# A change to a kernel

A Trainium2 kernel in raw Bass. Each change is traced through the code before it is run; then its result is given, and at the end why.

## The inputs

From the reference program:

~~~python
D_MODEL = 1024
BATCH = 1
SEQ = 512
DEPTH = 1
CTX_LEN = 256
GRID_W = 64
D_SSD = 1024
SSD_HEAD_DIM = 64
SSD_HEADS = D_SSD // SSD_HEAD_DIM
SSD_GROUPS = 4
SSD_HPG = SSD_HEADS // SSD_GROUPS
SSD_STATE = 128
SSD_CONV = 5
SSD_CHUNK = 128
D_CONV = 1024
SC_WIDTH = 3
D_MIX = D_SSD + D_CONV
XBC_DIM = D_SSD + 2 * SSD_GROUPS * SSD_STATE
IN_COLS = D_SSD + XBC_DIM + 2 * SSD_HEADS + 3 * D_CONV
PEER_HEADS = 8
PEER_N_KEYS = 128
PEER_N_EXPERTS = PEER_N_KEYS * PEER_N_KEYS
PEER_TOPK = 16
PEER_QUERY_DIM = 256
PEER_HALF = PEER_QUERY_DIM // 2
PEER_BLOCK = 128
N_MOD = 6
EPS = 1e-6
kernel_name = "hymba_ssd_shortconv_peer_prefix_block"
_drawn_inputs = setup_inputs
def setup_inputs(seed: int = 0) -> dict:
    key = jax.random.key(seed)
    ks = jax.random.split(key, 24)
    nrm = lambda k, shape, s: jax.random.normal(k, shape, jnp.float32) * s
    gain = lambda k, n: 1.0 + nrm(k, (DEPTH, n), 0.05)
    u = jax.random.uniform(ks[10], (DEPTH, 2, SSD_HEADS), jnp.float32)
    dt0 = jnp.exp(u * (np.log(0.1) - np.log(0.001)) + np.log(0.001)).astype(jnp.float32)
    dt_bias = dt0 + jnp.log(-jnp.expm1(-dt0))
    a_log = jnp.log(jax.random.uniform(ks[11], (DEPTH, 2, SSD_HEADS), jnp.float32, 1.0, 16.0))
    return {
        'x': nrm(ks[0], (BATCH, SEQ, D_MODEL), 1.0),
        'c': nrm(ks[1], (BATCH, D_MODEL), 1.0),
        'ctx': nrm(ks[2], (BATCH, CTX_LEN, D_MODEL), 1.0),
        'c_ctx': nrm(ks[3], (D_MODEL,), 1.0),
        'w_ada': nrm(ks[4], (DEPTH, D_MODEL, N_MOD * D_MODEL), 0.5 * D_MODEL ** -0.5),
        'b_ada': nrm(ks[5], (DEPTH, N_MOD * D_MODEL), 0.02),
        'g_pre_mix': gain(ks[6], D_MODEL),
        'g_post_mix': gain(ks[7], D_MODEL),
        'g_pre_ffn': gain(ks[8], D_MODEL),
        'g_post_ffn': gain(ks[9], D_MODEL),
        'w_in': nrm(ks[12], (DEPTH, D_MODEL, IN_COLS), D_MODEL ** -0.5),
        'ssd_conv_w': nrm(ks[13], (DEPTH, SSD_CONV, XBC_DIM), SSD_CONV ** -0.5),
        'ssd_conv_b': nrm(ks[14], (DEPTH, XBC_DIM), 0.02),
        'ssd_dt_bias': dt_bias,
        'ssd_a_log': a_log,
        'ssd_d': 1.0 + nrm(ks[15], (DEPTH, SSD_HEADS), 0.1),
        'ssd_norm_g': gain(ks[16], D_SSD),
        'sc_conv_w': nrm(ks[17], (DEPTH, SC_WIDTH, D_CONV), SC_WIDTH ** -0.5),
        'sc_norm_g': gain(ks[18], D_CONV),
        'w_out': nrm(ks[19], (DEPTH, D_MIX, D_MODEL), D_MIX ** -0.5),
        'peer_w_q': nrm(ks[20], (DEPTH, D_MODEL, PEER_HEADS * PEER_QUERY_DIM), D_MODEL ** -0.5),
        'peer_keys': nrm(ks[21], (DEPTH, PEER_HEADS, 2, PEER_N_KEYS, PEER_HALF), PEER_HALF ** -0.5),
        'peer_u': nrm(ks[22], (DEPTH, PEER_N_EXPERTS, D_MODEL), D_MODEL ** -0.5),
        'peer_v': nrm(ks[23], (DEPTH, PEER_N_EXPERTS, D_MODEL), D_MODEL ** -0.5),
    }
def setup_inputs(seed=0):
    import zlib
    import numpy as np
    out = dict(_drawn_inputs(seed))
    spreads = {}
    factors = {'g_post_ffn': 3.797}
    for name, (base, spread) in spreads.items():
        noise = np.random.default_rng([zlib.crc32(name.encode()), seed]).standard_normal(out[name].shape)
        drawn = base * np.exp(spread * noise) if base else spread * noise
        out[name] = __import__('jax').numpy.asarray(drawn.astype(out[name].dtype))
    for name, factor in factors.items():
        out[name] = (out[name] * factor).astype(out[name].dtype)
    return out
~~~

## The kernel

This version passes the check below. Parts that the changes do not touch are left out, as marked.

~~~python
# ... lines 1 to 3 stand in the diff
F32 = mybir.dt.float32
U32 = mybir.dt.uint32
ALU = mybir.AluOpType
ACT = mybir.ActivationFunctionType
AX = mybir.AxisListType.X
P = 128
EPS = 1e-6
KB = 256
CONV_K, SC_K = 5, 3
TOP = 16
NBANK = 8
# ... lines 15 to 21 stand in the diff
    LT, CT = SEQ // P, CTX // P
    NT = LT + CT
    HEADS = dt_bias.shape[2]
    XBC = conv_w.shape[2]
    NXB = XBC // P
    NX = D // P
    NG = (NXB - NX) // 2
    HPG = HEADS // NG
    HD = D // HEADS
    GW = HPG * HD
    NCTX = NX + NG
    NQ, NKEYS = keys.shape[1], keys.shape[2]
    PH = NQ // 2
    NE = PH * TOP
    WCOL = 256
# ... lines 37 to 39 left out
    WRING = 4
    NA = LT // 2
    HS = NA * P
# ... lines 43 to 102 left out
            plan += [(nm, n, h) for nm in ("of", "ob") for h in range(2)]
    plan.append(("ss", 0))
    plan += [("row", r, h) for r in range(4) for h in range(2)]
    plan += [("yT", m, h) for m in halves[0] for h in range(2)]
    plan += [("wo", nq, part, 0) for nq in range(4) for part in range(2)]
# ... lines 108 to 113 stand in the diff
    QB = NQ // 4
    units = [(2 * tp + i, 2 * qh + k) for tp in range(2) for qh in range(QB // 2) for i in range(2) for k in range(2)]
    assert len(set(units)) == LT * QB
    NUA = len(units) // 2
    groups = [(0, 0, (0,)), (0, 0, (1,))]
    groups += [(n // QB, n % QB, (0, 1)) for n in range(1, LT * QB)]
    def unit_steps(u):
        return [[("q", *u, 0)], [("q", *u, 1)], [("qT", *u), ("s", *u)]]
    late = []
# ... lines 123 to 126 left out
    for hq in range(4):
# ... lines 128 to 150 left out
    for i in range(16):
        add(n + i, ("wo", i // 4, i // 2 % 2, i % 2))
        if i % 4 == 3:
            add(n + i + 1, ("mix", i // 4))
    n += 17
# ... lines 156 to 177 stand in the diff
                BSEQ.append(("rank", g))
            if j % BP == 12:
                BSEQ.append(("norm", g))
        if j >= BT and j % BT in (0, 1, 3, 4):
            BSEQ.append(("fin", j // BT - 1, (0, 1, 3, 4).index(j % BT)))
    BSEQ.append(("vs", LT - 1))
    BSEQ += [("fin", LT - 1, n) for n in range(4)]
    used = [sum(b == i for b, _ in place.values()) for i in range(NBANK)]
    qring = []
    for step in BSEQ:
        if step[0] == "h2T":
# ... lines 189 to 195 stand in the diff
        elif step[0] == "proj":
            qring.append((*projs[step[1]], 1))
        elif step[0] == "yT":
            qring += [("yT", step[1], h) for h in range(2)]
        elif step[0] == "ss":
# ... lines 201 to 205 left out
    for t in range(LT):
        for h in range(2):
            b = 4 + 2 * (t % 2) + h
            place["vs", t, h] = (b, used[b] + t // 2)
    with ExitStack() as stack:
        def sb(name, shape, dt=F32):
            return stack.enter_context(nc.sbuf_tensor(name, shape, dt))
# ... lines 213 to 218 stand in the diff
                n *= d
            lo = int(kib * KB)
            v = arena[:, lo:lo + n]
            if len(dims) == 1:
                return v
            names = "abcd"[:len(dims)]
            return v.rearrange(f"p ({' '.join(names)}) -> p {' '.join(names)}", **dict(zip(names, dims)))
# ... lines 226 to 245 left out
        after, before = at(132, P), at(132.5, P)
        decay = at(48, 2, HPG * P)
        mdec = at(52, 2, HPG * P)
        yT = [at(56, NX, HS), at(40, NX, HS)]
        x1 = [at(k, NA, D) for k in (32, 144)]
        mixes = [at(144, NA, D), yB]
        h2s = [at(128, NA, D), at(40, NA, D)]
# ... lines 253 to 258 stand in the diff
        kTt = at(48, NQ, P)
        h2T = at(120, NA, KD, P)
        scur = at(104, NUA, 4, NKEYS)
        qt, qTt = at(152, 2, 512), at(156, 2, 4, P)
        gslot = [at(k, 2 * D) for k in (56, 64, 72, 80, 88, 96)]
        NGS = len(gslot)
        vbuf, vacc = at(160, D), at(164, D)
        onehot = at(168, 4, TOP, TOP)
        NDG = 4
        ident, ones = sb("ident", [P, P]), sb("ones", [P, P])
# ... lines 269 to 271 left out
        A_CW, A_CB, A_NG, A_SG, A_C = 0, 80, 96, 104, 112
# ... lines 273 to 297 left out
        eid = [small(344 + n, PH * TOP, dt=U32) for n in range(2)]
        gate = [small(346 + n, PH * TOP) for n in range(2)]
        dots, gelu, wexp = small(348, PH * TOP), small(349, PH * TOP), small(350, PH * TOP)
        sv, si = at(175.5, 4, TOP), at(175.75, 4, TOP).bitcast(U32)
        diag = smalls[:, 0:NDG * P].rearrange("p (n t) -> p n t", n=NDG)
        cand = [early[:, 0:2].rearrange("p a b -> p (a b)"), smalls[:, NDG * P + 14 * TOP:NDG * P + 30 * TOP]]
        part = lambda n, m: smalls[:, NDG * P + n * TOP:NDG * P + (n + m) * TOP].rearrange("p (l k) -> p l k", k=TOP)
# ... lines 305 to 309 left out
        full = [sem(f"bank{i}_full") for i in range(NBANK)]
        free = [sem(f"bank{i}_free") for i in range(NBANK)]
        s_rowsb = sem("late_vector_rows_loaded")
        s_rows, s_vec, s_x = sem("vector_rows_loaded"), sem("row_vectors_loaded"), sem("tokens_loaded")
        s_w = [sem(f"weights{i}_loaded") for i in range(WRING)]
        s_wused = sem("ada_weights_used")
        s_atri = sem("log_decays_masked")
        s_wdt, s_x1, s_keys = sem("dt_weights_loaded"), sem("tokens_reloaded"), sem("keys_loaded")
        s_cst2, s_const, s_dti = sem("constants_filled"), sem("constants_built"), sem("eps_set")
        s_wada, s_ak, s_asum = [sem(f"modulation_weights{i}_loaded") for i in range(2)], sem("product_added"), sem("products_summed")
        s_cs, s_mod1 = sem("silu_c_ready"), sem("mod1_ready")
        s_ss, s_sqrt, s_xn = sem("squares_summed"), sem("x_root_ready"), sem("x_normed")
        s_xb = sem("xbc_ready")
        s_dtx, s_dte, s_dtl = sem("dt_biased"), sem("dt_exp"), sem("dt_log")
        s_a, s_acs, s_edec = sem("decay_ready"), sem("acs_ready"), sem("decays_exp")
        s_xst, s_tri = sem("xst_ready"), sem("strict_triangles")
        s_sq, s_sqa = sem("sc_squared"), sem("sc_squares_added")
        s_m, s_mu, s_y = sem("mdec_ready"), sem("mdec_used"), sem("y_ready")
        s_gss, s_groot, s_yn = sem("group_squares"), sem("group_root"), sem("y_normed")
        s_scr, s_scn, s_mod2 = sem("sc_root"), sem("sc_normed"), sem("mod2_ready")
        s_mss, s_mr, s_x1n = sem("mix_squares"), sem("mix_root"), sem("x1_ready")
        s_xss, s_xr, s_h2 = sem("x1_squares"), sem("x1_root"), sem("h2_ready")
        s_scur, s_cv, s_ge = sem("scores_staged"), sem("candidates_ranked"), sem("gate_exp")
        s_gready, s_eid = sem("gates_ready"), sem("expert_ids_ready")
        s_gsl = [sem(f"row{i}_landed") for i in range(NGS)]
# ... lines 335 to 340 stand in the diff
        s_dve = sem("dve_step")
        def hT_tile(m, k):
            if m < LT:
                return hTl[:, m // NA, k, m % NA * P:(m % NA + 1) * P]
            return hTc[:, k, (m - LT) * P:(m - LT + 1) * P]
        def bank_of(name):
            return bank[place[name][0]]
        def claim(name):
            b, n = place[name]
            if n:
                nc.tensor.wait_ge(free[b], n)
            return bank[b]
        def filled(ins, name):
            ins.then_inc(full[place[name][0]], 1)
        def release(ins, name):
            ins.then_inc(free[place[name][0]], 1)
        def await_read(eng, name):
            b, n = place[name]
            eng.wait_ge(free[b], n + 1)
        def await_filled(eng, name):
            b, n = place[name]
            eng.wait_ge(full[b], n + 1)
        def await_bank(eng, name):
            await_filled(eng, name)
            return bank_of(name)
        def landed(eng, n):
            eng.wait_ge(s_gsl[n % NGS], 16 * (n // NGS + 1))
# ... lines 368 to 374 stand in the diff
            users.append(user)
        N_ADA1, N_ADA2 = 2 * D // WCOL, 4 * D // WCOL
        for n in range(N_ADA1):
            add_load(w_ada, n, ("ada1", n // 2) if n % 2 else n // 2 + 1)
        xbc_0 = len(loads)
# ... lines 380 to 386 stand in the diff
                add_load(w_in, n, ("z", n, half))
            for kind, n in projs:
                if n % 2 == 0:
                    proj_load[kind, n, half] = proj_load[kind, n + 1, half] = len(loads)
                    add_load(w_in, {"gc": T_GC, "v": T_V, "gb": T_GB}[kind] + n // 2, (kind, n + 1, half))
            wo_0[half] = len(loads)
# ... lines 393 to 413 stand in the diff
                    m = n - 2
                    src = x[0, m * P:(m + 1) * P] if m < LT else ctx_in[0, (m - LT) * P:(m - LT + 1) * P]
                    sp.dma_start(xin[:, m], src).then_inc(s_x, 16)
                if n >= WRING:
                    user = users[n - WRING]
                    if isinstance(user, int):
                        sp.wait_ge(s_wused, user)
# ... lines 421 to 426 stand in the diff
            sp.wait_ge(s_out, 16 * LT)
        @block.gpsimd
        def _(pool):
            nc.gpsimd.memset(ident[:], 0.0).then_inc(s_cst2, 1)
# ... lines 431 to 433 left out
            nc.gpsimd.iota(iota_i[:], pattern=[[1, TOP]], base=0, channel_multiplier=0).then_inc(s_cst2, 1)
# ... lines 435 to 444 left out
            await_filled(pool, ("ada1", 2))
# ... lines 446 to 448 left out
            for n in range(N_ADA2):
                g, i = n // 2, n % 2
                acc = asum[:, g % 2, i * WCOL:(i + 1) * WCOL]
                if i == 0 and g >= 2:
                    await_filled(pool, ("ada2", g - 2))
# ... lines 454 to 462 left out
                nc.gpsimd.tensor_tensor(acc, w[:, 0], w[:, 1], ALU.add).then_inc(s_ak, 1)
                pool.wait_ge(s_ak, 4 * n + 4)
                if i:
                    nc.gpsimd.sem_inc(s_asum, 1)
                if n + 2 < N_ADA2:
                    load_ada(n + 2)
            def squares(ct):
                await_read(pool, ("gb", ct, 0))
# ... lines 471 to 481 left out
            for kind, n in SCHED:
                if kind == "r":
                    m, g = n
                    b = m * NG + g
                    if b == 0:
                        await_filled(pool, ("st", len(steps) - 1, 1))
# ... lines 488 to 493 left out
                    for d, tri in enumerate((upper, lower)):
                        if b >= 2:
                            await_filled(pool, ("r", (b - 2) // NG, (b - 2) % NG))
# ... lines 497 to 501 left out
                    if waiting is not None:
                        squares(waiting)
                        waiting = None
                elif kind == "proj" and projs[n][0] == "gb":
                    if waiting is not None:
                        squares(waiting)
                    waiting = projs[n][1]
            if waiting is not None:
                squares(waiting)
            await_filled(pool, ("gb", NX - 1, 0))
            pool.dma_start(x1[0], x[0, 0:HS].rearrange("(m p) d -> p m d", p=P)).then_inc(s_x1, 16)
            await_filled(pool, ("ob", LT - 1, 1))
            pool.dma_start(kTt[:].rearrange("p a b -> p (a b)"), keys.rearrange("d a n -> d (a n)")).then_inc(s_keys, 16)
            await_filled(pool, ("wo", 3, 1, 0))
            for n in range(NPK):
                t, k = n // NE, n % NE
# ... lines 518 to 531 stand in the diff
            def weights(n):
                pe.wait_ge(s_w[n % WRING], 16 * (n // WRING + 1))
                return wring[:, n % WRING]
            pe.wait_ge(s_const, 1)
            pe.wait_ge(s_rows, 16)
# ... lines 537 to 554 left out
            await_read(pe, ("ada1", 3))
# ... lines 556 to 565 left out
            await_read(pe, ("hT", NT - 1, 0))
            await_read(pe, ("hT", NT - 1, 1))
            def project_T(name, w, j, hT):
                ps = claim(name)
                src = hT(0)
                dst = ps[:, :].rearrange("p (h n) -> p h n", h=2) if len(src.shape) == 3 else ps[:, 0:src.shape[1]]
# ... lines 572 to 598 left out
            def z_part(hq, half, i):
                name = ("z", hq, half)
                ps = claim(name) if i == 0 else bank_of(name)
                w = weights(z_0[half] + hq)
                for k in range(KD):
                    last = mm(ps[:, i * WCOL:(i + 1) * WCOL], hT_tile(halves[half][i], k), w[:, k, :],
                              start=(k == 0), stop=(k == KD - 1))
                if i:
                    filled(last, name)
# ... lines 608 to 611 left out
            for m in range(NT):
                src, lo = (xbl, m * P) if m < LT else (xbc_c, (m - LT) * P)
# ... lines 614 to 618 left out
            for m in range(NT):
                src, lo = (xbl, m * P) if m < LT else (xbc_c, (m - LT) * P)
# ... lines 621 to 633 left out
            def proj(n, half=0):
                name = (*projs[n], half)
                project_T(name, weights(proj_load[name]), name[1] % 2, lambda k: hTl[:, half, k, :])
# ... lines 637 to 662 left out
            def diagonal(mg):
# ... lines 664 to 668 left out
                for r in range(HPG):
                    h = g * HPG + r
                    col = (h % 8) * HD
# ... lines 672 to 691 left out
            def sum_squares(half):
                ps = claim(("ss", half))
                if half:
                    pe.wait_ge(s_sqaB, NX)
                else:
                    pe.wait_ge(s_sqa, NX)
# ... lines 698 to 710 left out
            def y_transpose(m):
# ... lines 712 to 718 left out
            def wo_part(nq, part, i, half):
                name = ("wo", nq, part, half)
                if i == 0:
                    ps = claim(name)
                    if part == 0 and nq == 0:
                        for m in halves[half]:
                            for h in range(2):
                                await_read(pe, ("yT", m, h))
                    if part == 1 and nq == 0 and half:
                        pe.wait_ge(s_scB, NX)
# ... lines 729 to 752 left out
            def query_half(m, q4, i):
                name = ("q", m, q4)
                if i == 0:
                    ps = claim(name)
# ... lines 757 to 763 stand in the diff
                if i:
                    filled(last, name)
            def query_T(m, q4):
                b = units.index((m, q4)) % 2
                ps = claim(("qT", m, q4))
                await_read(pe, ("q", m, q4))
# ... lines 770 to 772 left out
            def scores(m, q4):
                b = units.index((m, q4)) % 2
                ps = claim(("s", m, q4))
                pe.wait_ge(s_keys, 16)
                await_read(pe, ("qT", m, q4))
                for i in range(4):
# ... lines 779 to 802 stand in the diff
                    parts[kind](*n)
        @block.scalar
        def _(act):
            A = nc.scalar.activation
# ... lines 807 to 811 left out
            await_read(act, "rowsA")
            A(cs[:].rearrange("p v k -> p (v k)"), colA[:, A_C:A_C + 2 * KD], ACT.Silu).then_inc(s_cs, 1)
            act.wait_ge(s_x, NT * 16)
            for m in range(NT):
                A(junk[:, m], xin[:, m], ACT.Square, accum_out=ssum[:, m:m + 1]).then_inc(s_ss, 1)
            act.wait_ge(s_ss, NT)
            act.wait_ge(s_dti, 1)
            A(rstd[:], ssum[:], ACT.Sqrt, bias=epsc[:, 0:1], scale=1.0 / D).then_inc(s_sqrt, 1)
            for g in range(4):
                ps = await_bank(act, ("ada1", g))
                release(A(mrow1[0:2, g * 512:(g + 1) * 512], ps[0:2, :], ACT.Copy), ("ada1", g))
            act.wait_ge(s_mod1, 1)
            for m in range(NT):
                v = 0 if m < LT else 1
                ps = await_bank(act, ("hT", m, 0))
# ... lines 827 to 830 left out
            for ct in range(NXB):
                await_read(act, ("xl", ct))
                A(xbl[:, ct], xbl[:, ct], ACT.Silu).then_inc(s_xb, 1)
                if ct < NCTX:
                    await_read(act, ("xc", ct))
# ... lines 836 to 842 left out
            for hq in range(4):
                ps = await_bank(act, ("z", hq, 0))
                release(A(zs[:, :, hq * WCOL:(hq + 1) * WCOL], ps[:, :].rearrange("p (m n) -> p m n", m=NA), ACT.Silu),
                        ("z", hq, 0))
            for m in range(NT):
                ps = await_bank(act, ("xsT", m, 1))
                release(A(xs[:, m, 512:1024], ps[:, :], ACT.Copy), ("xsT", m, 1))
            for m in range(NT):
                ps = await_bank(act, ("bT", m))
# ... lines 852 to 856 left out
            def group_squares(m):
                if m < NA:
                    act.wait_ge(s_y, m + 1)
                    src, dst = zs[:, m], xs[:, m]
                else:
                    act.wait_ge(s_zy, 4)
                    src, dst = yB[:, m - NA], at(176, D)
                for g in range(NG):
                    k = m * NG + g
                    A(dst[:, g * GW:(g + 1) * GW], src[:, g * GW:(g + 1) * GW], ACT.Square,
                      accum_out=gss[:, k:k + 1]).then_inc(s_gss, 1)
# ... lines 868 to 871 left out
            def sc_root(half):
                await_read(act, ("ss", half))
                A(scss[:, half * NA:(half + 1) * NA], scss[:, half * NA:(half + 1) * NA], ACT.Sqrt, bias=epsc[:, 0:1],
                  scale=1.0 / D).then_inc(s_scr, 1)
# ... lines 876 to 898 left out
            def y_drain(m):
                ps = await_bank(act, ("yT", m, 0))
                lo = m % NA * P
                for k in range(4):
                    last = A(yT[m // NA][:, k, lo:lo + P], ps[:, k * P:(k + 1) * P], ACT.Copy,
                             scale=colA[:, A_NG + k:A_NG + k + 1])
                release(last, ("yT", m, 0))
            def sc_drain(nq, half):
                ps = await_bank(act, ("wo", nq, 1, half))
                if nq >= 2:
                    await_read(act, ("wo", nq - 2, 0, half))
                for i, m in enumerate(halves[half]):
                    last = A(sBt[:, nq % 2, i * WCOL:(i + 1) * WCOL], ps[:, i * WCOL:(i + 1) * WCOL], ACT.Copy,
                             scale=scss[:, m:m + 1])
                release(last, ("wo", nq, 1, half))
            def mix_root(half):
                a, b = half * NA, half * NA + NA
                act.wait_ge(s_mss, b)
                A(mrs[:, a:b], mss[:, a:b], ACT.Sqrt, bias=epsc[:, 0:1], scale=1.0 / D).then_inc(s_mr, 1)
            def x1_squares(m):
                act.wait_ge(s_x1n, m + 1)
                A(mix[m], x1t[m], ACT.Square, accum_out=xss[:, m:m + 1]).then_inc(s_xss, 1)
            def x1_root(half):
                a, b = half * NA, half * NA + NA
                act.wait_ge(s_xss, b)
                A(xrs[:, a:b], xss[:, a:b], ACT.Sqrt, bias=epsc[:, 0:1], scale=1.0 / D).then_inc(s_xr, 1)
# ... lines 925 to 929 left out
            await_read(act, ("wo", 3, 0, 0))
            for m in halves[0]:
                A(h2[m], mix[m], ACT.Square, accum_out=mss[:, m:m + 1]).then_inc(s_mss, 1)
# ... lines 933 to 936 left out
            def queries_T(m):
                for h in range(2):
                    ps = await_bank(act, ("h2T", m, h))
                    release(A(h2T[:, m % NA, 4 * h:4 * h + 4, :].rearrange("p k t -> p (k t)"), ps[:, :], ACT.Copy),
                            ("h2T", m, h))
            def query_half(m, q4, i):
                if i:
                    u = units.index((m, q4))
                    ps = await_bank(act, ("q", m, q4))
                    if u >= 2:
                        await_filled(act, ("qT", *units[u - 2]))
                    release(A(qt[:, u % 2], ps[:, :], ACT.Copy), ("q", m, q4))
            def query_T(m, q4):
                u = units.index((m, q4))
                ps = await_bank(act, ("qT", m, q4))
                if u >= 2:
                    await_filled(act, ("s", *units[u - 2]))
                release(A(qTt[:, u % 2].rearrange("p i t -> p (i t)"), ps[:, :], ACT.Copy), ("qT", m, q4))
            def scores(m, q4):
                ps = await_bank(act, ("s", m, q4))
                u = units.index((m, q4))
                if u >= NUA:
                    act.wait_ge(s_cv, max(g for g in range(len(groups)) if groups[g][0:2] == units[u - NUA]) + 1)
                release(A(scur[:, u % NUA].rearrange("p i n -> p (i n)"), ps[:, :], ACT.Copy), ("s", m, q4))
                await_read(act, ("s", m, q4))
                nc.scalar.sem_inc(s_scur, 1)
            def gates(g):
                nh = len(groups[g][2])
# ... lines 965 to 970 stand in the diff
                act.wait_ge(s_gelu, j + 1)
                h = 2 * j // TOP
                act.wait_ge(s_gready, h + 1 if h < 2 else h // 2 + 2)
# ... lines 974 to 983 stand in the diff
                for h in range(2):
                    ps = await_bank(act, ("vs", t, h))
                    release(A(vbuf[:, h * 512:(h + 1) * 512], ps[:, :], ACT.Copy), ("vs", t, h))
                await_read(act, ("vs", t, 1))
                nc.scalar.sem_inc(s_vcp, 1)
            def finish(t, n):
                if n == 2:
                    act.wait_ge(s_fss, t + 1)
                    A(frs[:], fss[:], ACT.Sqrt, bias=epsc[:, 0:1], scale=1.0 / D).then_inc(s_froot, 1)
            def late_z(hq, i):
                if i:
                    ps = await_bank(act, ("z", hq, 1))
                    if hq >= 2:
                        act.wait_ge(s_zy, hq - 1)
# ... lines 998 to 1001 left out
            def late_squares(ct):
                await_read(act, ("gb", ct, 1))
# ... lines 1004 to 1006 left out
                A(scT[1][:, ct], scT[1][:, ct], ACT.Copy, scale=colA[:, A_SG + ct:A_SG + ct + 1]).then_inc(s_scB, 1)
# ... lines 1008 to 1012 left out
            def late_n1(m):
                if m == NA:
                    await_read(act, ("wo", 3, 0, 1))
                A(h2[m], mix[m], ACT.Square, accum_out=mss[:, m:m + 1]).then_inc(s_mss, 1)
                if m == LT - 1:
                    mix_root(1)
            def late_n3(m):
                x1_squares(m)
# ... lines 1021 to 1027 stand in the diff
                if kind in parts:
                    parts[kind](*n)
        @block.vector
        def _(dve):
            V = nc.vector
# ... lines 1033 to 1042 left out
            def read_link(ins, name):
                release(ins, name)
                await_read(dve, name)
            V.memset(epsc[:], EPS).then_inc(s_dti, 1)
            ps = await_bank(dve, "rowsA")
            release(V.tensor_copy(colA[:], ps[:, 0:P]), "rowsA")
            ps = await_bank(dve, "rowsB")
# ... lines 1050 to 1054 left out
            ps = await_bank(dve, "ada1T")
# ... lines 1056 to 1063 left out
            for m in range(NT):
                v = 0 if m < LT else 1
                ps = await_bank(dve, ("hT", m, 1))
# ... lines 1067 to 1078 left out
            def ada_piece(g):
                ps = await_bank(dve, ("ada2", g))
# ... lines 1081 to 1159 left out
            def step(k):
# ... lines 1161 to 1166 left out
                dst = slots[i]
# ... lines 1168 to 1192 left out
            def proj(n):
                kind, ct = projs[n]
                if kind == "v":
                    conv(ct, 0)
                elif kind == "gb":
                    gated(ct, 0)
# ... lines 1199 to 1270 left out
            def y_drain(m):
                ps = await_bank(dve, ("yT", m, 1))
                lo = m % NA * P
# ... lines 1274 to 1347 left out
            def rank(g):
                t, q4, hs = groups[g]
                nh = len(hs)
                dve.wait_ge(s_scur, units.index((t, q4)) + 1)
                lists = [2 * i + side for i in range(nh) for side in range(2)]
                first = 2 * hs[0]
# ... lines 1354 to 1371 left out
                shape = [P, nl, TOP, TOP]
# ... lines 1373 to 1383 left out
                after(step)
                e = e12[:].rearrange("p (h s) k -> p h s k", s=2)
                step = post(V.scalar_tensor_tensor(out=e[:, 0:nh, 0], in0=e[:, 0:nh, 0], scalar=float(NKEYS),
                                                   in1=e[:, 0:nh, 1], op0=ALU.mult, op1=ALU.add))
# ... lines 1388 to 1395 stand in the diff
                nh = len(hs)
                lo = (2 * q4 + hs[0]) * TOP
                dve.wait_ge(s_ge, g + 1)
                link(V.tensor_reduce(gsum[:, 0:nh], gaten[:, 0:nh], AX, ALU.add))
                link(V.reciprocal(ginv[:, 0:nh], gsum[:, 0:nh]))
# ... lines 1401 to 1435 stand in the diff
                    V.tensor_tensor_reduce(h2[t], vbuf, vbuf, 1.0, 0.0, ALU.mult, ALU.add,
                                           fss[:]).then_inc(s_fss, 1)
                elif n == 3:
                    dve.wait_ge(s_froot, t + 1)
# ... lines 1440 to 1442 left out
                    V.tensor_tensor(x1t[t], x1t[t], h2[t], ALU.add).then_inc(s_fin, 1)
            def late_z(hq):
                await_read(dve, ("z", hq, 1))
# ... lines 1446 to 1449 left out
                V.sem_inc(s_zy, 1)
# ... lines 1451 to 1457 left out
            parts = {"rank": rank_end, "norm": gate_norm, "pk": pick, "vs": products, "fin": finish,
                     "zy": late_z, "gn": group_scale, "conv": lambda ct: conv(ct, 1),
                     "gate": lambda ct: gated(ct, 1), "sqa": late_squares, "yT": y_drain, "ss": lambda: sc_sum(1),
                     "sx": lambda: sc_inverse(1), "mix": lambda nq: wo_drain(nq, 1), "n2": add_mix, "n4": modulated}
            for kind, *n in BSEQ:
# ... lines 1463 to 1469 stand in the diff
def _layout(np, inputs):
    i = {name: np.asarray(a) for name, a in inputs.items()}
    d, xbc, dt = i["x"].shape[2], i["ssd_conv_w"].shape[2], 2 * i["ssd_dt_bias"].shape[2]
    rows = lambda *names: np.concatenate([i[name].reshape(-1, P) for name in names])
    w_in, w_out, keys = i["w_in"][0], i["w_out"][0], i["peer_keys"][0]
    i["rows_a"] = rows("ssd_conv_w", "ssd_conv_b", "ssd_norm_g", "sc_norm_g", "c", "c_ctx")
    i["rows_b"] = rows("sc_conv_w", "g_pre_mix", "g_post_mix", "g_pre_ffn", "g_post_ffn", "b_ada")
    i["w_ada"] = _tiles(np, i["w_ada"][0])
    i["w_in"] = _tiles(np, np.concatenate([w_in[:, :d + xbc], w_in[:, d + xbc + dt:]], axis=1))
    i["w_dt"] = w_in[:, d + xbc:d + xbc + dt].reshape(-1, P, dt).transpose(1, 0, 2).reshape(P, -1)
# ... lines 1480 to 1485 stand in the diff
    import numpy as np
    import concourse.bacc as bacc
    from concourse.bass_utils import run_bass_kernel_spmd
    nc = bacc.Bacc("TRN2", target_bir_lowering=False, num_devices=1)
    arrays, args = {}, []
    inputs = _layout(np, inputs)
    for name in _INS:
        a = np.ascontiguousarray(inputs[name])
        arrays[f"in_{name}"] = a
        args.append(nc.dram_tensor(f"in_{name}", a.shape, mybir.dt.from_np(a.dtype), kind="ExternalInput").ap())
# ... lines 1496 to 1499 left out
~~~

## The check

Each version is built for the chip and then run in the instruction-level simulator with its race detector on. The run must end, and the outputs must be finite and agree with the reference within bounds. A version can fail by a data race, a semaphore race, a deadlock, NaN or inf, wrong values, a read of memory that it has not written, or a refusal by the build. The simulator fills memory that was never written with NaN and refuses most reads of bytes that still belong to an earlier tile.

## Change 1, to the kernel above

~~~diff
--- before.py
+++ after.py
@@ -1,3 +1,4 @@
+import itertools
 from contextlib import ExitStack
 import concourse.bass as bass
 from concourse import mybir
@@ -15,7 +16,7 @@
 GRID = 64
 TINY = -3.0e38
 def build(nc, x, ctx_in, rows_a, rows_b, w_ada, w_in, w_dt, conv_w, dt_bias, a_log, d_skip, w_out, w_q, keys,
-          uv_tab, out):
+          uv_tab, u_cols, out):
     SEQ, D = x.shape[1], x.shape[2]
     CTX = ctx_in.shape[1]
     KD = D // P
@@ -108,6 +109,12 @@
     place = {name: (n % NBANK, n // NBANK) for n, name in enumerate(plan)}
     assert len(place) == len(plan)
     NPK = LT * NE
+    NROW = NPK // LT * NA
+    NEXP = u_cols.shape[0] * WCOL
+    NS = u_cols.shape[0]
+    VSW = D + 2 * P
+    VCOL, SCOL = P, (0, P + D)
+    GW_ROW, VLO, SLO = D + P, (P, 0), (0, D)
     NBT = NPK // 2
     BT = NE // 2
     BP = TOP
@@ -156,22 +163,31 @@
     for i, kind in enumerate(("n1", "n2", "n3", "n4")):
         add(n + 2 * i, (kind, NA))
         add(n + 2 * i + 1, (kind, NA + 1))
-    side = [s for u in units[2:NUA] for s in unit_steps(u)]
-    side += late
-    UB = 88
-    assert len(side) < UB
-    side += [[] for _ in range(UB - len(side))]
-    side[UB - 2].append(("h2T", NA))
-    side[UB - 1].append(("h2T", NA + 1))
-    side += [s for u in units[NUA:] for s in unit_steps(u)]
+    first = [s for u in units[2:NUA] for s in unit_steps(u)] + late
+    first += [[("h2T", NA)], [("h2T", NA + 1)]]
+    side = [[] for _ in range(NBT)]
+    for n, items in enumerate(first):
+        side[n // 2] += items
+    S_A, S_B = 28, 48
+    half_u = (len(units) - NUA) // 2
+    block = [[s for u in units[NUA + i * half_u:NUA + (i + 1) * half_u] for s in unit_steps(u)] for i in range(2)]
+    score = lambda a, b: [[("S", c)] for c in range(a, b)]
+    pace = lambda items: 7.0 if items[0][0] == "S" else 3.0
+    at_j = len(first) / 2
+    for earliest, part in ((0, score(0, S_A)), (0, block[0]), (0, score(S_A, S_B)), (100, block[1]),
+                           (0, score(S_B, NS))):
+        at_j = max(at_j, earliest)
+        for items in part:
+            side[int(at_j)] += items
+            at_j += pace(items) / 6.5
+    assert at_j < NA * BT
     BSEQ = [("h2T", 0)] + sum(unit_steps(units[0]), []) + [("rank", 0), ("norm", 0), ("rank", 1), ("norm", 1)]
     BSEQ += sum(unit_steps(units[1]), []) + [("h2T", 1)]
     for j in range(NBT):
         if j and j % BT == 0:
             BSEQ.append(("vs", j // BT - 1))
         BSEQ.append(("pk", j))
-        if j < len(side):
-            BSEQ += side[j]
+        BSEQ += side[j]
         g = j // BP + 2
         if g < len(groups):
             if j % BP == 11:
@@ -189,7 +205,7 @@
             qring += [("h2T", step[1], h) for h in range(2)]
         elif step[0] == "q" and step[3] == 0:
             qring.append(step[:3])
-        elif step[0] in ("qT", "s"):
+        elif step[0] in ("qT", "s", "S"):
             qring.append(step)
         elif step[0] == "z" and step[2] == 0:
             qring.append(("z", step[1], 1))
@@ -213,6 +229,8 @@
         def sem(name):
             return stack.enter_context(nc.semaphore(name))
         arena = sb("arena", [P, 196 * KB])
+        vs = nc.dram_tensor("values_scores", [NEXP, VSW], F32).ap()
+        vs_rows = vs.rearrange("e (a t) -> (e a) t", t=P)
         def at(kib, *dims):
             n = 1
             for d in dims:
@@ -253,6 +271,7 @@
         mix, h2 = ([v[m // NA][:, m % NA] for m in range(LT)] for v in (mixes, h2s))
         x1t = [x1[m // NA][:, m % NA] for m in range(LT)]
         sBt = at(176, 2, 512)
+        sst = at(176, 2, 2, NA, P)
         ROW_GT1, ROW_GT2, ROW_SC2, ROW_SH2 = range(4)
         rows = [at(k, D) for k in (180, 184, 188, 192)]
         wqs = [wring[:, n] for n in range(WRING)]
@@ -335,6 +354,9 @@
         s_dot, s_gelu, s_wexp = sem("dot_done"), sem("gelu_ready"), sem("weights_ready")
         s_diag, s_peused, s_vadd = sem("diagonal_ready"), sem("row_multiplied"), sem("row_added")
         s_vcp = sem("products_copied")
+        s_vcopy = sem("values_copied")
+        s_sst = [sem(f"scores{i}_stored") for i in range(2)]
+        s_wd, s_diagd = sem("dense_weight_ready"), sem("dense_diagonal_ready")
         s_fss, s_froot, s_fin, s_out = sem("out_squares"), sem("out_root"), sem("out_ready"), sem("out_stored")
         s_zy, s_sqB, s_sqaB = sem("late_z_multiplied"), sem("late_sc_squared"), sem("late_sc_squares_added")
         s_scB, s_x1B = sem("late_sc_scaled"), sem("late_tokens_reloaded")
@@ -368,7 +390,16 @@
         def row_u(n):
             return gslot[n % NGS][:, 0:D]
         def row_v(n):
-            return gslot[n % NGS][:, D:2 * D]
+            lo = D if n < NROW else VLO[n // NE - NA]
+            return gslot[n % NGS][:, lo:lo + D]
+        def row_s(n):
+            lo = SLO[n // NE - NA]
+            return gslot[n % NGS][:, lo:lo + P]
+        def by_pe(n):
+            return n % 2 == 1 if n >= NROW else n % 4 == 3
+        pe_rows = list(itertools.accumulate(int(by_pe(n)) for n in range(NPK)))
+        def dve_rows(n):
+            return n + 1 - pe_rows[n]
         loads, users = [], []
         def add_load(w, j, user):
             loads.append((w, j))
@@ -380,7 +411,7 @@
         for n in range(XBC // WCOL):
             ct = 2 * n + 1
             add_load(w_in, T_XBC + n, ("xc" if ct < NCTX else "xl", ct))
-        z_0, proj_load, wo_0, wq_0 = [0, 0], {}, [0, 0], [0, 0]
+        z_0, proj_load, wo_0 = [0, 0], {}, [0, 0]
         def mixer_loads(half):
             z_0[half] = len(loads)
             for n in range(D // WCOL):
@@ -393,21 +424,45 @@
             for n in range(D // WCOL):
                 for part in range(2):
                     add_load(w_out, part * (D // WCOL) + n, ("wo", n, part, half))
-        def query_loads(half):
-            wq_0[half] = len(loads)
-            for n in range(2 * QB):
+        q_load, s_load = {}, {}
+        def query_loads(half, q4s):
+            for n in range(2 * q4s[0], 2 * q4s[-1] + 2):
                 last = [u for u in units if u[1] == n // 2 and u[0] in halves[half]][-1]
+                q_load[half, n] = len(loads)
                 add_load(w_q, n, ("q", *last))
+        def score_loads(a, b):
+            for c in range(a, b):
+                s_load[c] = len(loads)
+                add_load(u_cols, c, ("S", c))
         mixer_loads(0)
-        query_loads(0)
+        query_loads(0, range(QB))
         mixer_loads(1)
-        query_loads(1)
+        late_x = len(loads)
+        score_loads(0, S_A)
+        query_loads(1, range(QB // 2))
+        score_loads(S_A, S_B)
+        query_loads(1, range(QB // 2, QB))
+        score_loads(S_B, NS)
+        NCOPY = 64
+        CROW = NEXP // NCOPY
+        copies, copied = {}, 0
+        for n in range(xbc_0, proj_load["gc", 0, 0] + 3 * NX // 2):
+            more = 4 if n < z_0[0] else 2
+            copies[n] = range(copied, min(copied + more, NCOPY))
+            copied += len(copies[n])
+        assert copied == NCOPY
         block = stack.enter_context(nc.Block())
         @block.sync
         def _(sp):
+            def store_scores(c):
+                await_read(sp, ("S", c))
+                for m, col in enumerate(SCOL):
+                    dst = vs[c * WCOL:(c + 1) * WCOL, col:col + P].rearrange("(j e) t -> e j t", e=P)
+                    sp.dma_start(dst, sst[:, c % 2, :, m]).then_inc(s_sst[c % 2], 16)
+            stored = 0
             sp.dma_start(rowA, rows_a).then_inc(s_rows, 16)
             for n, (w, j) in enumerate(loads):
-                if n == wq_0[1]:
+                if n == late_x:
                     await_filled(sp, ("ss", 1))
                     sp.dma_start(x1[1], x[0, HS:SEQ].rearrange("(m p) d -> p m d", p=P)).then_inc(s_x1B, 16)
                 if 2 <= n < 2 + NT:
@@ -421,6 +476,14 @@
                     else:
                         await_filled(sp, user)
                 sp.dma_start(wring[:, n % WRING].rearrange("p k n -> p (k n)"), w[j]).then_inc(s_w[n % WRING], 16)
+                for i in copies.get(n, ()):
+                    rows_ = slice(i * CROW, (i + 1) * CROW)
+                    sp.dma_start(vs[rows_, VCOL:VCOL + D], uv_tab[0][rows_, D:2 * D]).then_inc(s_vcopy, 16)
+                while stored < NS and s_load[stored] < n - WRING:
+                    store_scores(stored)
+                    stored += 1
+            for c in range(stored, NS):
+                store_scores(c)
             for t in range(LT):
                 sp.wait_ge(s_fin, t + 1)
                 sp.dma_start(out[0, t * P:(t + 1) * P, :], x1t[t]).then_inc(s_out, 16)
@@ -518,14 +581,21 @@
                 if n % TOP == 0:
                     h = n // TOP
                     pool.wait_ge(s_eid, h + 1 if h < 2 else h // 2 + 2)
+                if n == NROW:
+                    pool.wait_ge(s_vcopy, 16 * NCOPY)
+                    for i in range(2):
+                        pool.wait_ge(s_sst[i], 16 * NS)
                 if n >= NGS:
-                    if n % 2:
-                        pool.wait_ge(s_peused, (n - NGS) // 2 + 1)
+                    if by_pe(n - NGS):
+                        pool.wait_ge(s_peused, pe_rows[n - NGS])
                     else:
-                        pool.wait_ge(s_vadd, (n - NGS) // 2 + 1)
-                nc.gpsimd.indirect_dma_start(
-                    gslot[n % NGS], None, uv_tab[0], bass.IndirectOffsetOnAxis(eid[t % 2][:, k:k + 1], 0)
-                ).then_inc(s_gsl[n % NGS], 16)
+                        pool.wait_ge(s_vadd, dve_rows(n - NGS))
+                which = bass.IndirectOffsetOnAxis(eid[t % 2][:, k:k + 1], 0)
+                if n < NROW:
+                    nc.gpsimd.indirect_dma_start(gslot[n % NGS], None, uv_tab[0], which).then_inc(s_gsl[n % NGS], 16)
+                else:
+                    nc.gpsimd.indirect_dma_start(gslot[n % NGS][:, 0:GW_ROW], None, vs_rows, which
+                                                 ).then_inc(s_gsl[n % NGS], 16)
         @block.tensor
         def _(pe):
             mm, tr = nc.tensor.matmul, nc.tensor.transpose
@@ -757,7 +827,7 @@
                     await_read(pe, ("h2T", m, 1))
                 else:
                     ps = bank_of(name)
-                w = weights(wq_0[m // NA] + 2 * q4 + i)
+                w = weights(q_load[m // NA, 2 * q4 + i])
                 for k in range(KD):
                     last = mm(ps[:, i * WCOL:(i + 1) * WCOL], h2T[:, m % NA, k, :], w[:, k, :],
                               start=(k == 0), stop=(k == KD - 1))
@@ -779,24 +849,42 @@
                     last = mm(ps[:, i * P:(i + 1) * P], qTt[:, b, i, :], kTt[:, 4 * q4 + i, :],
                               start=True, stop=True)
                 filled(last, ("s", m, q4))
+            def expert_scores(c):
+                ps = claim(("S", c))
+                if c == 0:
+                    await_read(pe, ("h2T", LT - 1, 1))
+                w = weights(s_load[c])
+                for j in range(2):
+                    dst = ps[:, j * NA * P:(j + 1) * NA * P].rearrange("p (m t) -> p m t", m=NA)
+                    for k in range(KD):
+                        last = mm(dst, w[:, k, j * P:(j + 1) * P], h2T[:, :, k, :], start=(k == 0), stop=(k == KD - 1))
+                filled(last, ("S", c))
             def add_row(j):
-                t, i, n = j // BT, j % BT, 2 * j + 1
-                acc = [claim(("vs", t, h)) if i == 0 else bank_of(("vs", t, h)) for h in range(2)]
-                pe.wait_ge(s_diag, j + 1)
-                landed(pe, n)
-                for h in range(2):
-                    last = mm(acc[h][:, :], diag[:, j % NDG], row_v(n)[:, h * 512:(h + 1) * 512],
-                              start=(i == 0), stop=(i == BT - 1))
-                    if i == BT - 1 and h == 0:
-                        filled(last, ("vs", t, 0))
-                if i < BT - 1:
-                    last.then_inc(s_peused, 1)
-                else:
-                    filled(last, ("vs", t, 1))
-                    await_filled(pe, ("vs", t, 1))
-                    nc.tensor.sem_inc(s_peused, 1)
+                for n in (2 * j, 2 * j + 1):
+                    if not by_pe(n):
+                        continue
+                    t, q = n // NE, pe_rows[n] - 1
+                    begin = q == (pe_rows[t * NE - 1] if t else 0)
+                    end = pe_rows[n] == pe_rows[(t + 1) * NE - 1]
+                    acc = [claim(("vs", t, h)) if begin else bank_of(("vs", t, h)) for h in range(2)]
+                    if n < NROW:
+                        pe.wait_ge(s_diag, q + 1)
+                    else:
+                        pe.wait_ge(s_diagd, q + 1 - pe_rows[NROW - 1])
+                    landed(pe, n)
+                    for h in range(2):
+                        last = mm(acc[h][:, :], diag[:, q % NDG], row_v(n)[:, h * 512:(h + 1) * 512],
+                                  start=begin, stop=end)
+                        if end and h == 0:
+                            filled(last, ("vs", t, 0))
+                    if end:
+                        filled(last, ("vs", t, 1))
+                        await_filled(pe, ("vs", t, 1))
+                        nc.tensor.sem_inc(s_peused, 1)
+                    else:
+                        last.then_inc(s_peused, 1)
             parts = {"h2T": queries_T, "q": query_half, "qT": query_T, "s": scores, "pk": add_row,
-                     "z": lambda hq, i: z_part(hq, 1, i), "proj": lambda n: proj(n, 1), "yT": y_transpose,
+                     "S": expert_scores, "z": lambda hq, i: z_part(hq, 1, i), "proj": lambda n: proj(n, 1), "yT": y_transpose,
                      "ss": lambda: sum_squares(1), "wo": lambda nq, part, i: wo_part(nq, part, i, 1)}
             for kind, *n in BSEQ:
                 if kind in parts:
@@ -965,6 +1053,8 @@
                 act.wait_ge(s_cv, g + 1)
                 A(gaten[:, 0:nh], gaten[:, 0:nh], ACT.Exp).then_inc(s_ge, 1)
             def pick(j):
+                if 2 * j >= NROW:
+                    return
                 t, k = j // BT, 2 * j % NE
                 act.wait_ge(s_dot, 2 * j + 2)
                 A(gelu[:, k:k + 2], dots[:, k:k + 2], ACT.Gelu_apprx_tanh).then_inc(s_gelu, 1)
@@ -974,10 +1064,17 @@
                 for i in range(2):
                     A(wexp[:, k + i:k + i + 1], gate[t % 2][:, k + i:k + i + 1], ACT.Copy,
                       scale=gelu[:, k + i:k + i + 1]).then_inc(s_wexp, 1)
-                act.wait_ge(s_wexp, 2 * j + 2)
-                if j >= NDG:
-                    act.wait_ge(s_peused, j - NDG + 1)
-                A(diag[:, j % NDG], ident[:], ACT.Copy, scale=wexp[:, k + 1:k + 2]).then_inc(s_diag, 1)
+                if by_pe(2 * j + 1):
+                    q = pe_rows[2 * j + 1] - 1
+                    act.wait_ge(s_wexp, 2 * j + 2)
+                    if q >= NDG:
+                        act.wait_ge(s_peused, q - NDG + 1)
+                    A(diag[:, q % NDG], ident[:], ACT.Copy, scale=wexp[:, k + 1:k + 2]).then_inc(s_diag, 1)
+            def expert_scores(c):
+                ps = await_bank(act, ("S", c))
+                if c >= 2:
+                    act.wait_ge(s_sst[c % 2], 32 * (c // 2))
+                release(A(sst[:, c % 2].rearrange("p j m t -> p (j m t)"), ps[:, :], ACT.Gelu_apprx_tanh), ("S", c))
             def products(t):
                 if t:
                     act.wait_ge(s_fin, t)
@@ -1021,7 +1118,7 @@
                 if m == LT - 1:
                     x1_root(1)
             parts = {"h2T": queries_T, "q": query_half, "qT": query_T, "s": scores, "rank": gates,
-                     "pk": pick, "vs": products, "fin": finish, "z": late_z, "gs": group_squares,
+                     "S": expert_scores, "pk": pick, "vs": products, "fin": finish, "z": late_z, "gs": group_squares,
                      "gr": lambda: group_root(1), "proj": late_proj, "sq": late_squares, "yT": y_drain,
                      "sr": lambda: sc_root(1), "wo": late_wo, "n1": late_n1, "n3": late_n3}
             for kind, *n in BSEQ:
@@ -1388,8 +1485,12 @@
                 yield
                 after(step)
                 lo = (2 * q4 + hs[0]) * TOP
-                V.tensor_copy(eid[t % 2][:, lo:lo + nh * TOP].rearrange("p (h k) -> p h k", k=TOP),
-                              e[:, 0:nh, 0]).then_inc(s_eid, 1)
+                ids = eid[t % 2][:, lo:lo + nh * TOP].rearrange("p (h k) -> p h k", k=TOP)
+                if t < NA:
+                    V.tensor_copy(ids, e[:, 0:nh, 0]).then_inc(s_eid, 1)
+                else:
+                    V.tensor_scalar(ids, e[:, 0:nh, 0], float(VSW // P), float(t - NA), ALU.mult, ALU.add
+                                    ).then_inc(s_eid, 1)
                 yield
             def gate_norm(g):
                 t, q4, hs = groups[g]
@@ -1401,35 +1502,58 @@
                 V.tensor_tensor(gate[t % 2][:, lo:lo + nh * TOP].rearrange("p (h k) -> p h k", k=TOP), gaten[:, 0:nh],
                                 ginv[:, 0:nh].unsqueeze(2).to_broadcast([P, nh, TOP]), ALU.mult).then_inc(s_gready, 1)
             ranking = None
-            def pick(j):
+            def rank_on(j):
                 nonlocal ranking
-                t = j // BT
-                for n in (2 * j, 2 * j + 1):
-                    landed(dve, n)
-                    k = n % NE
-                    V.tensor_tensor_reduce(row_u(n), row_u(n), h2[t], 1.0, 0.0, ALU.mult, ALU.add,
-                                           dots[:, k:k + 1]).then_inc(s_dot, 1)
                 g = j // BP + 2
                 if j % BP < 12 and g < len(groups):
                     if j % BP == 0:
                         ranking = rank(g)
                     for _ in range(4):
                         next(ranking, None)
-                n = 2 * j
-                w = wexp[:, n % NE:n % NE + 1]
-                dve.wait_ge(s_wexp, n + 1)
-                if j % BT == 0:
+            def add_value(n, w):
+                if n % NE == 0:
                     V.tensor_scalar(vacc, row_v(n), w, None, ALU.mult).then_inc(s_vadd, 1)
                 else:
-                    dve.wait_ge(s_vadd, j)
+                    dve.wait_ge(s_vadd, dve_rows(n) - 1)
                     V.scalar_tensor_tensor(out=vacc, in0=row_v(n), scalar=w, in1=vacc,
                                            op0=ALU.mult, op1=ALU.add).then_inc(s_vadd, 1)
+            def pick(j):
+                t = j // BT
+                if t >= NA:
+                    pick_dense(j)
+                    return
+                for n in (2 * j, 2 * j + 1):
+                    landed(dve, n)
+                    k = n % NE
+                    V.tensor_tensor_reduce(row_u(n), row_u(n), h2[t], 1.0, 0.0, ALU.mult, ALU.add,
+                                           dots[:, k:k + 1]).then_inc(s_dot, 1)
+                rank_on(j)
+                for n in (2 * j, 2 * j + 1):
+                    if not by_pe(n):
+                        dve.wait_ge(s_wexp, n + 1)
+                        add_value(n, wexp[:, n % NE:n % NE + 1])
+            def pick_dense(j):
+                t = j // BT
+                if 2 * j % TOP == 0:
+                    dve.wait_ge(s_gready, 2 * j // TOP // 2 + 2)
+                n, k = 2 * j, 2 * j % NE
+                landed(dve, n)
+                V.scalar_tensor_tensor(out=row_s(n), in0=row_s(n), scalar=gate[t % 2][:, k:k + 1], in1=ident[:],
+                                       op0=ALU.mult, op1=ALU.mult, accum_out=dots[:, k:k + 1]).then_inc(s_wd, 1)
+                q = pe_rows[n + 1] - 1
+                landed(dve, n + 1)
+                dve.wait_ge(s_peused, q - NDG + 1)
+                V.scalar_tensor_tensor(out=diag[:, q % NDG], in0=row_s(n + 1), scalar=gate[t % 2][:, k + 1:k + 2],
+                                       in1=ident[:], op0=ALU.mult, op1=ALU.mult).then_inc(s_diagd, 1)
+                rank_on(j)
+                dve.wait_ge(s_wd, j - NROW // 2 + 1)
+                add_value(n, dots[:, k:k + 1])
             def rank_end(g):
                 for _ in rank(g) if g < 2 else ranking:
                     pass
             def products(t):
                 dve.wait_ge(s_vcp, t + 1)
-                dve.wait_ge(s_vadd, (t + 1) * BT)
+                dve.wait_ge(s_vadd, dve_rows((t + 1) * NE - 1))
                 link(V.tensor_tensor(vbuf, vbuf, vacc, ALU.add))
             def finish(t, n):
                 if n == 1:
@@ -1463,7 +1587,7 @@
                 if kind in parts:
                     parts[kind](*n)
 _INS = ["x", "ctx", "rows_a", "rows_b", "w_ada", "w_in", "w_dt", "ssd_conv_w", "ssd_dt_bias", "ssd_a_log", "ssd_d",
-        "w_out", "peer_w_q", "peer_keys", "peer_uv"]
+        "w_out", "peer_w_q", "peer_keys", "peer_uv", "peer_u_cols"]
 def _tiles(np, w):
     k, n = w.shape[0] // P, w.shape[1] // 256
     return w.reshape(k, P, n, 256).transpose(2, 1, 0, 3).reshape(n, P, k * 256)
@@ -1480,6 +1604,7 @@
     i["w_out"] = np.concatenate([_tiles(np, w_out[:d]), _tiles(np, w_out[d:])])
     i["peer_w_q"] = _tiles(np, i["peer_w_q"][0])
     i["peer_keys"] = keys.reshape(-1, *keys.shape[2:]).transpose(2, 0, 1)
+    i["peer_u_cols"] = _tiles(np, i["peer_u"][0].T)
     i["peer_uv"] = np.concatenate([i["peer_u"], i["peer_v"]], axis=2)
     return i
 def kernel(**inputs):
~~~

### Trace

1. The diff in order.
- Imports and signature: `itertools`, `u_cols`.
- Constants: `NROW`, `NS`, `VSW`, `VLO`, `SLO`, `SCOL`.
- Schedule: late steps go two to a pick, and ("S", c) steps join `side` and `qring`.
- Memory: DRAM `vs` and its view `vs_rows`; `sst` at 176 KiB.
- Semaphores: `s_vcopy`, `s_sst` (two), `s_wd`, `s_diagd`.
- Row bookkeeping: `row_v`, `row_s`, `by_pe`, `pe_rows`, `dve_rows`.
- Sync: weight-load order, value copies and score stores.
- Pool: slot-free waits and the second gather form.
- PE: `expert_scores`, and a new `add_row`.
- ScalarE: a shortened `pick`, and score evacuation.
- VectorE: id scaling, `add_value`, `pick_dense`, and the `products` wait.
- Host: `peer_u_cols`.

2. Sizes. `NQ`=16, so `QB`=4, `units` has 16 entries and `NUA`=8. `NE`=128, `NPK`=512, `NBT`=256, `BT`=64 and `NROW`=256. `_tiles` of a [1024, 16384] matrix gives [64, 128, 2048], so `NS`=64 and `NEXP`=16384. Each load fills one ring slot of 8 x 256. `VSW`=1280.

3. Table layout. A row holds S0 in columns 0..127, V in 128..1151 and S1 in 1152..1279. The id is e*10 + (t-2) in units of 128 elements. For t=2 the gather starts at S0: scores at 0, values at 128, matching `SLO[0]`, `VLO[0]`. For t=3 it starts at V: values at 0, scores at 1024, matching `SLO[1]`=D. The last expert with t=3 starts at 16383*1280+128 and reads 1152, ending exactly at the table end. The largest id is 163831, below 2^24, so VectorE's fp32 arithmetic keeps it exact.

4. Does a gather with a 128-wide source row and a 1152-wide destination work? The intent is an index stride of 128 with a run of 1152. The Trainium skill does not say how the builder derives that run, and no printed line refuses it. This remains a residual risk.

5. Who writes `vs`? Copies: loads 8..15 take 4 each and loads 16..31 take 2 each, making 32+32=64, so the assertion holds. They fill columns 128..1151. `store_scores` fills the other two column blocks for every 256-row chunk. At n=256 pool waits for `s_vcopy` at 16*64 and each `s_sst` at 1024. Each parity has 32 chunks of two DMAs, 32*32=1024. These are complete totals, so no partial DMA increment can stand in for a landing.

6. Score orientation. PE puts experts on output partitions, columns (j, m, t), with `h2T[:, :, k, :]` of shape [128, 2, 128]. Two groups of 256 columns share a bank. The j=1 `start` clears bits over the bank, but group 0 is already finished and the Trainium skill's PSUM page says data is not cleared. Evacuation keeps (j, m, t); the store sends `sst[:, c%2, :, m]` as [e, j, t] to rows (j e). The shapes agree.

7. `sst` reuse. Chunk c waits for `32 * (c // 2)`: c=2 waits for 32, c=31 for 480, c=63 for 992. Those are exactly the totals of earlier chunks of the same parity. The DMA reads after `await_read(sp, ("S", c))`, hence after the evacuation. `sst` spans 176 to 180 KiB, the place of `sBt`. The first S matmul waits for the last `h2T` drain, which follows the late mix and normalisation, so `sBt` is finished.

8. Can sync and ScalarE block each other? Store c is issued at load s_load[c]+5, after the user of load s_load[c]+1 is filled. Around S27 the next four loads are q0..q3. Store 26 comes at the q3 load and needs S27 filled; S28's evacuation needs store 26 only. Store 27 comes with the S28 load, after ("q",3,0), and S29 needs it. PE reaches those first. At the end stores 0..58 are issued in the loop and 59..63 after it; S63 needs store 61, and each wait refers to an earlier ScalarE step. No cycle.

9. Weight ring order. Loads run S0..27, q0..3, S28..47, q4..7, S48..63. `at_j` never falls, so the use order is the same. The block with q4 in 0,1 needs four q weights together, and exactly four slots hold them.

10. Score staging reuse. Unit 15 overwrites unit 7=(1,3), ranked as group 8 in picks 96..107; its S step comes at least 5.08 picks after 100, so at pick 105 or later. Unit 11 needs group 6, ranked in 64..75, and its place depends on the length of `late`. Lines that fix that length and place `s_cv` are omitted, so this is not settled to the step. Adding 64*7/6.5 + 24*3/6.5, about 80 picks, to `len(first)/2` must stay below 128. The assertion guards that, and all scores are then requested before pick 128.

11. Could the pool wait for stores block that? Picks through 127 use rows 0..255, all gathered before the wait. Scores need none of rows 256 onward. Closed.

12. Row ownership. For n<256 PE takes n%4==3: 32 rows per tile, `pe_rows[255]`=64. Afterwards odd rows, 64 per tile. At j=0 VectorE adds rows 0 and 1; at j=1 row 2, with PE row 3, q=0. Row 6's gather waits `dve_rows(0)`=1; row 9 waits `pe_rows[3]`=1; row 257 waits `pe_rows[251]`=63, since 251%4==3. For t=2, `begin` is q=64; `end` is count 128 at row 383. Banks 4,5 are claimed on their second use.

13. Diagonal hand-over. Row 257 has q=64. VectorE waits `s_peused` at 61, meaning q=60 with the same slot is read. PE waits `s_diagd` at 64+1-64=1. The last, q=191, waits 188 and signals 128. ScalarE's earlier write of that slot is ordered through `s_diag` and PE.

14. Dense arithmetic. Each partition's gathered score vector holds its expert's score for all 128 tokens; `ident` selects its own. The result is gate times gelu, accumulated into `dots`, while the PE form is a diagonal matrix. `s_wd` is awaited at j-127: 1 at j=128, 128 at j=255. Is `gate` ready? j=128 waits `s_gready` for 10, and group 9 is normalised at pick 124. `gate[0]`'s old readers finished before the VectorE waits on `s_wexp`.

15. `vacc`. `add_value` waits for `dve_rows(n) - 1`: row 1 waits 1, row 258 waits `dve_rows(258)-1`=193, which is 192 plus row 256. `products(3)` waits `dve_rows(511)`=320. Those match the increments 96+96+64+64.

16. Weighing. Waits, counts, layout and ring order agree wherever they are printed. The riskiest new access is the gather from DRAM `vs`, ordered by the three full-count waits at `n == NROW`. What remains is acceptance of the wide gather and the hidden `s_cv` position. The forecast is a pass.

Verdict before the run: it passes the check (chance of passing: 75 in 100).

### Result

The version passed the check. It also gave the right result on a Trainium2 chip.

## Why change 1 passed

A near version deadlocked:

~~~text
DeadlockException: Deadlock detected!
simulate(): machine quiescent with 7 timeline(s) still parked — deadlock:
  Core 0: PE waits for ACT, ACT waits for SP, SP waits for PE.
  Core 0: PE is stuck at I-5878 (EventSemaphore, just before kernel.py:874): diagonal_ready (Sem181) is 33 and must be >= 34. ACT I-8565 (Activation, kernel.py:1070) would add 1, but comes 6 instructions after I-8556, where ACT is stuck; 30 more instructions would add to it.
[cut]
~~~

From that version to this one:

~~~diff
--- before.py
+++ after.py
@@ -460,4 +460,5 @@
                     dst = vs[c * WCOL:(c + 1) * WCOL, col:col + P].rearrange("(j e) t -> e j t", e=P)
                     sp.dma_start(dst, sst[:, c % 2, :, m]).then_inc(s_sst[c % 2], 16)
+            stored = 0
             sp.dma_start(rowA, rows_a).then_inc(s_rows, 16)
             for n, (w, j) in enumerate(loads):
@@ -479,7 +480,8 @@
                     rows_ = slice(i * CROW, (i + 1) * CROW)
                     sp.dma_start(vs[rows_, VCOL:VCOL + D], uv_tab[0][rows_, D:2 * D]).then_inc(s_vcopy, 16)
-                if w is u_cols and j >= WRING + 1:
-                    store_scores(j - WRING - 1)
-            for c in range(NS - WRING - 1, NS):
+                while stored < NS and s_load[stored] < n - WRING:
+                    store_scores(stored)
+                    stored += 1
+            for c in range(stored, NS):
                 store_scores(c)
             for t in range(LT):
~~~

Most fragile is the loop between score evacuation, score stores and weight loads. ScalarE writes `sst` for c only after `act.wait_ge(s_sst[c % 2], 32 * (c // 2))`. The store signalling this shares SP's in-order stream with loads that wait on PE.

The near version issued `store_scores(j - WRING - 1)` only when `w is u_cols`. Store 23 therefore came with load S28, behind query loads q0..q3. That load waits for q0's user, ("q", 3, 0), whose PE step comes after S27. S25's evacuation needs 32*12=384, hence store 23. ScalarE stops, its later diagonals never come, and PE never reaches the query. This matches "PE waits for ACT, ACT waits for SP, SP waits for PE", with `diagonal_ready` at 33 below 34 (q=33, row 135, pick 67). That I-8556 is S25's evacuation is likely; the message names neither it nor the load SP waits at.

Now `while stored < NS and s_load[stored] < n - WRING` counts every load. Store 23 comes at q0, after S24 is filled; stores 24, 25 and 26 come at q1, q2 and q3. Store 27 comes at S28, needed first by S29, which follows the first late queries. The deciding rule comes from code and message: an in-order issuer must not hold a release behind a wait depending on it.

The trace in hindsight. The forecast was right. Step 8 decided it: store c goes at load `s_load[c]+5` even across the q0..q3 run, store 26 at q3, store 27 at S28, stores 59..63 after the loop. These recount correctly. The pass, and the correct chip result, settle step 4's doubt about the 1152-wide gather from 128-wide rows. They also settle for this schedule step 10's open `s_cv` position, which rested on left-out lines; step 7's claim that `sBt` is finished leaned partly on such lines too.

To carry over. When one in-order queue both loads a ring and issues the stores that free a staging buffer, trace the stretch where another kind of load interrupts the stored kind, and check that each store is issued before the first load whose wait depends on it.
